# A change to a kernel

A Trainium2 kernel in raw Bass. Each change is traced through the code before it is run; then its result is given, and at the end why.

## The inputs

From the reference program:

~~~python
D_MODEL = 1024
BATCH = 1
SEQ = 1024
DEPTH = 2
GRID_W = 64
CTX_LEN = 256
EPS = 1e-6
NEG = -1e30
Q_BLOCK = 128
ROPE_DIM = 64
ROPE_THETA = 10000.0
A_HEADS = 8
A_KV_HEADS = 2
A_HEAD_DIM = ROPE_DIM
A_WINDOW = 128
B_HEADS = 4
B_HEAD_DIM = ROPE_DIM
C_HEADS = 4
C_Q_RANK = 256
C_KV_RANK = 128
C_NOPE_DIM = 128
C_ROPE_DIM = ROPE_DIM
C_V_DIM = 128
D_HEADS = 8
D_HEAD_DIM = 64
D_WIN_ROWS = 8
D_WIN_COLS = 16
MIX_EVEN = A_HEADS * A_HEAD_DIM + B_HEADS * 2 * B_HEAD_DIM
MIX_ODD = C_HEADS * C_V_DIM + D_HEADS * D_HEAD_DIM
EVEN_SPLITS = (A_HEADS * A_HEAD_DIM, A_KV_HEADS * A_HEAD_DIM, A_KV_HEADS * A_HEAD_DIM, B_HEADS * 2 * B_HEAD_DIM, B_HEADS * 2 * B_HEAD_DIM, B_HEADS * 2 * B_HEAD_DIM, MIX_EVEN)
ODD_SPLITS = (C_Q_RANK, C_KV_RANK, C_ROPE_DIM, D_HEADS * D_HEAD_DIM, D_HEADS * D_HEAD_DIM, D_HEADS * D_HEAD_DIM, MIX_ODD)
IN_EVEN = sum(EVEN_SPLITS)
IN_ODD = sum(ODD_SPLITS)
DEPTH_2 = 1
PLE_DIM = 256
HEAD_DIM = 64
ATTN_WIDTH = D_MODEL // 2
SSM_GROUP = 16
def setup_inputs(seed=0):
    out = dict(first_inputs(seed))
    for name, value in second_inputs(seed + 1).items():
        if name != "x":
            out[name + "_2"] = value
    return out
def setup_inputs(seed=0):
    import zlib
    import numpy as np
    out = dict(_drawn_inputs(seed))
    spreads = {}
    factors = {'ev_norm_g': 8.0,
     'ev_b_ada': 3.395,
     'ev_a_sink': 8.0,
     'ev_b_lambda': 8.0,
     'ev_b_subln_g': 8.0,
     'od_norm_g': 8.0,
     'od_b_ada': 4.978,
     'od_c_q_norm_g': 8.0,
     'od_c_kv_norm_g': 8.0,
     'od_d_rpb': 8.0,
     'final_norm_g': 3.056,
     'mix_norm_2': 8.0,
     'q_norm_2': 8.0,
     'k_norm_2': 8.0,
     'lambda_re_2': 64.0,
     'lambda_im_2': 55.016,
     'log_dt_2': 57.976,
     'b_re_2': 64.0,
     'b_im_2': 64.0,
     'c_re_2': 64.0,
     'c_im_2': 64.0,
     'b_glu_2': 40.836,
     'ple_norm_2': 64.0,
     'p_2': 2.893,
     'w_ple_gate_2': 4.329,
     'w_ple_proj_2': 2.895}
    for name, (base, spread) in spreads.items():
        noise = np.random.default_rng([zlib.crc32(name.encode()), seed]).standard_normal(out[name].shape)
        drawn = base * np.exp(spread * noise) if base else spread * noise
        out[name] = jnp.asarray(drawn.astype(out[name].dtype))
    for name, factor in factors.items():
        out[name] = (out[name] * factor).astype(out[name].dtype)
    return out
~~~

## The kernel

This version passes the check below. Parts that the changes do not touch are left out, as marked.

~~~python
import math
from contextlib import ExitStack
import numpy as np
import concourse.bass as bass
from concourse import mybir
F32 = mybir.dt.float32
ACT = mybir.ActivationFunctionType
ALU = mybir.AluOpType
AX_X = mybir.AxisListType.X
P = 128
D = 1024
KC = D // P
S = 1024
# ... lines 14 to 43 left out
    mult = dilated_multiplicity(delta)
# ... lines 45 to 87 left out
def build(nc, io, out):
    x, ctx_in = io["x"][0], io["ctx"][0]
    ctx = ExitStack()
    with ctx:
        def sb(name, n, dt=F32):
            return ctx.enter_context(nc.sbuf_tensor(name, [P, n], dt))
        def sem(name):
            return ctx.enter_context(nc.semaphore(name))
        dram = lambda name, shape: nc.dram_tensor(name, shape, F32, kind="Internal").ap()
        x_mid = dram("x_mid", [S + L, D])
        x_out = dram("x_out", [S, D])
        x_mix = dram("x_mix", [S, D])
        y_window = dram("y_window", [P, 4, S + L])
        inverse_window = dram("inverse_window", [8, S + L])
        y_even = dram("y_even", [S + L, D])
        y_grid = dram("y_grid", [P, 4, S])
        inverse_grid = dram("inverse_grid", [8, S])
# ... lines 105 to 111 stand in the diff
        end_weights = dram("end_weights", [P, 4096])
        out_weights = dram("out_weights", [2, P, 2304])
        rotations = dram("rotations", [P, 4096])
        toeplitz = dram("toeplitz", [16, 32, P])
        rpb_table = dram("rpb_table", [8, 8, 31, 24])
        hT = sb("hT", KC * (S + L))
        RQ = sb("RQ", 16384)
        RW = sb("RW", 2 * 4096)
        RP = sb("RP", 7168)
        RX = sb("RX", 3 * 1024)
# ... lines 122 to 131 left out
        hT3 = hT[:, :].rearrange("p (k t) -> p k t", k=KC)
# ... lines 133 to 207 left out
        s_bglu = sem("glu_bias_loaded")
        s_wglu = sem("glu_weights_loaded")
# ... lines 210 to 216 stand in the diff
        s_yglu = sem("ssm_output_ready")
        s_yssm = sem("ssm_output_stored")
# ... lines 219 to 222 left out
        s_pw = sem("embedding_weights_loaded")
# ... lines 224 to 264 left out
        def new_weights(src, k, ncols, slot=None):
            if slot is None:
                slot = (len(slot_weights[0]) + len(slot_weights[1])) % 2
            before = slot_weights[slot][-1] if slot_weights[slot] else None
            weights.append({"src": src, "k": k, "c": ncols, "last": None, "slot": slot, "loads": 1,
                            "before": before, "nth": len(slot_weights[slot])})
            slot_weights[slot].append(len(weights) - 1)
            return len(weights) - 1
        def kview(ap):
            return ap.rearrange("(k p) c -> p k c", p=P)
        def w_buf(n):
            w = weights[n]
            o, home = (w["slot"] % 2 * 4096, RW) if w["slot"] < 2 else ((w["slot"] - 2) * 4096, RQ)
            return home[:, o:o + w["k"] * w["c"]].rearrange("p (k c) -> p k c", k=w["k"])
        def wait_weights(eng, n):
            eng.wait_ge(s_w[weights[n]["slot"]], 16 * weights[n]["loads"] * (weights[n]["nth"] + 1))
# ... lines 281 to 284 left out
        def plan_ada_chunk(a):
            j = len(a["w"]) + (0 if a["part"] == "cols" else 4)
            step = {"n": None, "fill": None, "turned": []}
            if len(a["w"]) < a["chunks"]:
                first = a["layer"] == 0 and a["part"] == "cols"
                n = new_weights(kview(a["w_ada"][:, j * 512:(j + 1) * 512]), KC, 512, slot=2 + j if first else None)
# ... lines 291 to 305 left out
        def plan_groups(tiles, gain, modulated, by_columns=False):
# ... lines 307 to 309 left out
                g = {"tiles": tiles[at:at + n], "first": xn_count[0] + at, "after": None, "gain": gain, "mod": modulated,
                     "j": 1 if tiles[at] >= NT else 0, "by_columns": by_columns, "fills": [None] * KC, "planned": 0, "side": None}
# ... lines 312 to 336 left out
        def plan_proj(src, k, ncols, kind, tiles, dst, side="dve", turns=0, lhs=None, gain=None, y=None, turned_by=None,
                      back=False, hooks=None, jobs={}, needs={}, w=None, beside=None, beside_at={}, ahead=None, ahead_at=None,
                      absorb_at={}):
# ... lines 340 to 364 left out
                r["tiles"].append(j)
# ... lines 366 to 382 left out
        def new_columns(w, pieces):
            seven_slabs[0] += 1
            return {"n": None, "w": w, "pieces": pieces, "ready": 4 * seven_slabs[0]}
# ... lines 386 to 423 left out
        def plan_seven(kind, src, tiles, dst, plain, pieces, sums_at, first_at, y=None, gain=None, back=False, turned_by=None, ahead=(),
                       ahead_sums=None, in_classes=False):
# ... lines 426 to 445 left out
                r["tiles"].append(j)
# ... lines 447 to 462 left out
                r["tiles"] += [a, b]
            if kind == "gate":
                y_free[first:] = [(s_stage, j["st"] + 1) for j in r["tiles"]]
# ... lines 466 to 468 left out
        def plan_across(src, dst, columns, sums_at, first_at, y, inverse, context, back, ahead=()):
# ... lines 470 to 652 left out
                r["tiles"].append({"t": t, "m": [None, None], "x": new_x(), "xn": xn_count[0] + i, "rq": None, "rq2": None, "at": i,
                                   "turned": None})
            def turn_later(i):
                r["tiles"][i]["turned"] = turn.new("act")
# ... lines 657 to 663 left out
                pair = {"at": p, "tiles": r["tiles"][2 * p:2 * p + 2], "quads": [None, None]}
                r["pairs_out"].append(pair)
                for name in ("rq", "rq2") if kind == "final" else ("rq",):
                    for j in pair["tiles"]:
# ... lines 668 to 673 left out
                        for i, j in enumerate(pair["tiles"]):
# ... lines 675 to 708 left out
            r["tiles"] = [{"t": t, "m": main.new("dve"), "hook": None, "jobs": jobs.get(t, []), "now": now.get(t, []),
                           "needs": {4: gs[1], 8: gs[2]}.get(t)} for t in tiles]
            for j in r["tiles"]:
# ... lines 712 to 714 left out
                    r["tiles"][i]["f"] = turn.new("act")
                    r["tiles"][i]["st"] = new_stage(r["tiles"][i]["f"])
# ... lines 717 to 735 left out
            return local + [{"at": at, "k0": S, "w": L, "add": None}], tiles
# ... lines 737 to 764 left out
        at = lambda home, *cs: [home[:, c:c + 1024] for c in cs]
        columns = [at(RQ, 10240, 11264, 12288, 13312), at(RQ, 14336, 15360) + at(RX, 0, 1024)]
# ... lines 767 to 819 left out
        columns = [[RQ[:, 9216 + 1024 * i:10240 + 1024 * i] for i in range(4)],
                   [RQ[:, 13312 + 1024 * i:14336 + 1024 * i] for i in range(3)] + [RP[:, 6144:7168]]]
        stages.append(plan_crossed([kview(wo[:, 448:960]), kview(wo[:, 960:1472])], [qdT, kdT], columns,
                                   [RP[:, c:c + 2048] for c in (0, 2048, 4096, 0)], RS[:, 768:1024]))
        stages.append(plan_seven("copy", kview(wo[:, 1472:1984]), with_ctx, vd, 2,
                                 [RP[:, 4096 + 1024 * i:5120 + 1024 * i] for i in range(3)], RP[:, 0:4096], RS[:, 768:1024]))
# ... lines 826 to 844 left out
        at = lambda home, *cs: [home[:, c:c + 1024] for c in cs]
        columns = [at(RX, 0, 1024) + at(RQ, 12288, 13312), at(RQ, 14336, 8192, 9216, 11264)]
        stages.append(plan_seven("gate", kview(wo[:, 1984:2496]), tokens, yT2[:, 0:4, :], 2, at(RQ, 8192, 9216, 11264),
                                 *gate_homes, (y_odd, 0), back=True))
        stages.append(plan_across(kview(wo[:, 2496:3008]), yT2[:, 4:8, :], columns, *gate_homes, y_grid, inverse_grid, False, True))
        out_pieces = [[RQ[:, c:c + 1024] for c in cs] for cs in ((8192, 9216, 11264), (12288, 13312, 14336))]
        out_groups = [((2, 1, 0), 0, 2), ((2, 1, 1), 0, 2), ((2, 1, 2), 0, 2), ((3, 0, 2), 0, 2)]
        stages.append(plan_out_pairs(io["od_w_out"][0], tokens, yT2, x_mid, x_out, "final", 2, False, out_groups,
# ... lines 853 to 860 left out
        stages += [prep,
                   plan_proj(kview(w2[:, 1024:1536]), KC, 512, "copy", tokens[:4], vl, side="act",
                             jobs=turns_mix, needs={0: gs[0]}),
                   plan_proj(kview(w2[:, 2048:2560]), KC, 512, "ssm_in", tokens, u_ssm, side="act", lhs="h8",
                             hooks={1: "c", 2: "end", 5: "toeplitz"}, needs={0: gs[1]}),
                   ]
        stages[-2]["tiles"][2]["turned_behind"] = (1, 3, 5, 7)
        stages[-2]["tiles"][3]["turned_behind"] = (0, 2, 4, 6)
        mask_dilated = RM[:, 0:832]
        far_values = [[RX[:, 512 * i:512 * i + 512] for i in range(4)],
                      [RX[:, 2048:2560], RX[:, 2560:3072], RP[:, 3072:3584], RP[:, 3584:4096]]]
# ... lines 872 to 878 left out
                pieces = [{"at": 0, "k0": P * key_tiles[0], "w": w, "far": far, "add": mask_dilated[:, end - w:end]}]
# ... lines 880 to 884 left out
        stages += [plan_seven(kind, kview(w2[:, c:c + 512]), ts, dst_j, 0, homes[j % 2], RP[:, 0:4096], YR[:, 0:256],
# ... lines 886 to 894 left out
        ssm = {"kind": "ssm", "gates": [], "attention": [], "send": [], "quads": []}
        gate_w = [new_weights(kview(w2[:, c:c + 512]), KC, 512) for c in (2560, 1536)]
        def plan_gate():
            n = len(ssm["gates"])
# ... lines 899 to 906 stand in the diff
            view = home.rearrange("p (i k t) -> p i k t", i=4, k=4)
            gate_rows.append(new_rows(None, *block, [view[:, i] for i in range(4)]))
            gate_rows[-1]["n"] = gate_w[1]
        def plan_gate_quad(g, b):
            q = new_quad(token_columns[g], gate_rows[1 - b])
            weights[gate_w[1]]["last"] = q["p3"]
            q["halves"] = []
            for j in (1, 0):
                n = len(ssm["gates"])
                e = {"n": n, "w": gate_w[1], "a": n - 8, "b": 2 * b + j, "tok": slice(512 * g, 512 * g + 512)}
                ssm["attention"].append(e)
                ssm["gates"].append(e)
                q["halves"].append(e)
            ssm["quads"].append(q)
# ... lines 921 to 936 left out
        ssm["columns"], ssm["rows"] = token_columns, gate_rows
# ... lines 938 to 940 left out
        gated_columns = RQ[:, 4096:8192].rearrange("p (k t) -> p k t", k=4)
        def product_of(i):
            return gated_columns[:, :, P * i:P * i + P], product_turned(i)
# ... lines 944 to 946 left out
        mix_pieces = [[hT3[:, 4 * j:4 * j + 4, 512 + 256 * i:768 + 256 * i] for i in range(3)] for j in range(2)]
        mix_groups = [((2, 0, 2), 0, 2), ((2, 1, 0), 0, 2), ((2, 1, 2), 0, 2), ((3, 0, 0), 0, 2)]
        stages.append(plan_out_pairs(io["w_out_2"][0], tokens, None, x_out, x_mix, "plain", 3, False, mix_groups,
                                     mix_pieces, last_sums_at))
        gs = stages[-1]["groups"]
        out_mix = stages[-1]
        ple = {"kind": "ple", "w": [], "tiles": [], "pairs_ple": [], "slabs": [], "order": []}
        for j in range(2):
            n = new_weights(kview(io["w_ple_gate_2"][0][:, 512 * j:512 * j + 512]), KC, 512)
# ... lines 956 to 958 left out
        ple["tiles"] = [{"t": t, "x": new_x(), "fg": [None, None], "fp": [None, None], "jobs": [[], []]} for t in tokens]
        for p in range(4):
            pair = {"at": p, "tiles": ple["tiles"][2 * p:2 * p + 2], "quads": [None, None]}
            ple["pairs_ple"].append(pair)
            if p:
                pair["rows"] = new_rows(hT3, 2 * p, 2 * p + 1, last_sums_at(p))
            for c in range(2):
                if p == 0:
                    for i, j in enumerate(pair["tiles"]):
# ... lines 968 to 972 left out
                else:
                    pair["quads"][c] = new_quad(ple["slabs"][c], pair["rows"])
                    for i in (1, 0):
                        pair["tiles"][i]["fp"][c] = main.new("dve")
# ... lines 977 to 981 left out
        for i, st in enumerate(stages):
# ... lines 983 to 985 left out
        def xn_slot(i):
            return RP[:, (i % 7) * 1024:(i % 7 + 1) * 1024]
# ... lines 988 to 990 left out
            if i < out_even["tiles"][0]["x"]:
# ... lines 992 to 1027 left out
        w_proj = RQ[:, 10240:12288].rearrange("p (k c) -> p k c", k=2)
# ... lines 1029 to 1035 left out
                    for j in s["tiles"]:
# ... lines 1037 to 1050 left out
        last_norm = all_stages[1]["tiles"][-1]["xn"]
        row_m = RM[:, 0:1024]
        bank_o = psum[:, 7, :]
        def pair_turned(c):
            return RP[:, 5120 + c % 4 * 512:5632 + c % 4 * 512]
        def turned_diff(u, ch):
            if ch["home"]:
                return RS[:, 512 + 256 * (u["at"] % 2):768 + 256 * (u["at"] % 2)]
            return RP[:, 5120 + 1024 * (u["at"] % 2):6144 + 1024 * (u["at"] % 2)]
# ... lines 1060 to 1062 left out
        def turned_half(ch, half):
            at = 5120 + ch["c"] % 4 * 512
            v = RP[:, at:at + P * len(ch["tiles"])].rearrange("p (i q) -> p i q", q=P)
# ... lines 1066 to 1083 left out
        def normed_out(g, k, src):
            t0, n = g["tiles"][0] * P, len(g["tiles"]) * P
            if not g["by_columns"] or t0 >= S:
                return hT3[:, k, t0:t0 + n], src
            o = hT3[:, k, 0:S].rearrange("p (b r c) -> p r b c", b=8, r=16)[:, t0 // 64:(t0 + n) // 64]
# ... lines 1089 to 1094 left out
        end_turned = RP[:, 0:4096].rearrange("p (r j n) -> p r j n", r=16, j=2)
        ca = [v.rearrange("p (r t c) -> p r t c", r=16, t=9) for v in (RQ[:, 8192:10496], RP[:, 4096:6400])]
# ... lines 1097 to 1099 left out
        rot_made = [RP[:, 2048 * i:2048 * i + 2048].rearrange("p (r m) -> p r m", r=16) for i in range(2)]
# ... lines 1101 to 1103 left out
        vst = [v.rearrange("p (r m) -> p r m", r=16) for v in (RX[:, 0:2048], RP[:, 4096:6144])]
        xst = [RQ[:, 12288 + 2048 * i:14336 + 2048 * i].rearrange("p (r m) -> p r m", r=16) for i in range(2)]
# ... lines 1106 to 1112 stand in the diff
            return RQ[:, 12288 + 512 * (i % 2):12800 + 512 * (i % 2)]
        def y_tile(i):
# ... lines 1115 to 1131 left out
        def _(sp):
            row = lambda ap, n: ap.rearrange("(a n) -> a n", a=1).broadcast_to([P, n])
            for n in range(n_weights):
# ... lines 1135 to 1154 left out
                if n == even_cols["w"][3]:
                    sp.dma_start(w_buf(f)[:, 4:KC, :], weights[f]["src"][:, 4:KC, :]).then_inc(s_w[weights[f]["slot"]], 16)
                if n in even_cols["w"]:
                    for i in range(2):
                        sp.dma_start(w_buf(n)[:, :, 256 * i:256 * i + 256], w["src"][:, :, i, :]).then_inc(s_w[w["slot"]], 16)
                elif n != f:
                    sp.dma_start(w_buf(n), w["src"]).then_inc(s_w[w["slot"]], 16)
# ... lines 1162 to 1166 left out
                j = ple["tiles"][i]
# ... lines 1168 to 1171 left out
                sp.wait_ge(s_final[r], 32 * len(range(r, len(ple["tiles"]), 4)))
        @block.gpsimd
        def _(gp):
            xs_stored = [0, 0, 0, 0]
            def load_x(j, src, need_xn=None):
                s = j["x"] % 4
                if xs_stored[s]:
                    gp.wait_ge(s_xs[s], xs_stored[s])
                gp.dma_start(x_slot(j["x"]), src).then_inc(s_x[s], 16)
# ... lines 1181 to 1184 left out
            def load_y_and_gate(j):
                i, t = j["at"], j["t"]
                rows = slice(t * P, (t + 1) * P)
                if i >= 3:
                    turn.wait_full(gp, out_mix["tiles"][i - 3]["turned"])
                n = t
                gp.wait_ge(s_gstore[n % 3], 16 * (n // 3 + 1))
                gp.dma_start(y_tile(i), y_ssm[rows, :]).then_inc(s_yg[i % 3], 16)
                gp.dma_start(gate_tile(i), gate_2[rows, :]).then_inc(s_yg[i % 3], 16)
# ... lines 1194 to 1212 left out
            for si, st in enumerate(stages):
                k = st["kind"]
                if k == "norm":
                    for j in st["tiles"]:
# ... lines 1217 to 1233 left out
                elif k == "ssm_prep":
                    turn.wait_drained(gp, prep["wt"][-1])
                    gp.dma_start(end_weights, RP[:, 0:4096]).then_inc(s_kept[0], 16)
                    gp.wait_ge(s_ca, 1)
                    gp.dma_start(out_weights[0], RQ[:, 8192:10496]).then_inc(s_kept[1], 16)
                    gp.dma_start(out_weights[1], RP[:, 4096:6400]).then_inc(s_kept[1], 16)
# ... lines 1240 to 1243 left out
                    for i in [q["rows"]["after"] for q in dilated_queries["seven"][:2]]:
                        gp.dma_start(rotations[:, 2048 * i:2048 * i + 2048], RP[:, 2048 * i:2048 * i + 2048]).then_inc(s_kept[3 + i], 16)
# ... lines 1246 to 1250 left out
                        gp.wait_ge(s_xn, out_odd["tiles"][-1]["xn"] + 1)
# ... lines 1252 to 1283 left out
                        gp.tensor_scalar(slots[:, 2 * (u["at"] % 3):2 * (u["at"] % 3) + 2, u["w"]],
                                         sink[:, 2 * u["hp"]:2 * u["hp"] + 2], 1.0, None, ALU.mult).then_inc(s_sink, 1)
# ... lines 1286 to 1348 left out
                elif k == "gate":
                    for j in st["tiles"]:
# ... lines 1351 to 1355 left out
                        gp.dma_start(RP[:, 512 * (g % 4):512 * (g % 4) + 512],
# ... lines 1357 to 1359 left out
                elif k in ("gated", "final", "plain"):
# ... lines 1361 to 1372 left out
                    if k == "final":
                        main.wait_drained(gp, att_grid["inverses"])
# ... lines 1375 to 1386 stand in the diff
                        if i >= 1 and i + 3 < len(ts):
                            gp.wait_ge(s_xn, ts[i - 1]["xn"] + 1)
                            load_x(ts[i + 3], src_of(ts[i + 3]))
                        if st["gated_here"] and i == 1:
                            load_y_and_gate(ts[7])
                elif k == "ssm":
# ... lines 1393 to 1399 left out
                    gp.memset(RP[:, 0:4096], 0.0).then_inc(s_loc0, 1)
# ... lines 1401 to 1408 left out
                    def attention_step(ins):
                        products[0] += 1
                        ins.then_inc(s_att_step, 1)
                        gp.wait_ge(s_att_step, products[0])
                    def load_attention(e):
                        i = e["a"] % 2
                        gp.dma_start(att_y[i], y_dil[:, e["b"], e["tok"]]).then_inc(s_att[i], 16)
                        for lane in range(2):
                            head = 2 * e["b"] + lane
                            gp.dma_start(att_inverse[i][64 * lane:64 * lane + 64, :],
                                         inverse_dil[head:head + 1, e["tok"]].broadcast_to([64, 512])).then_inc(s_att[i], 16)
                    def store_gate(e):
                        n, a, slot = e["n"], e["a"], stage_slot(e["n"])
                        if a is None:
                            main.wait_drained(gp, e["m"])
                            gp.dma_start(gate_2[e["t"] * P:(e["t"] + 1) * P, :], slot).then_inc(s_gstore[n % 3], 16)
                            return
                        y = att_y[a % 2]
# ... lines 1427 to 1438 stand in the diff
                    load_attention(st["attention"][1])
                    for e in st["gates"][:8]:
                        store_gate(e)
                    gp.wait_ge(s_ssm, 1)
                    gp.dma_start(wglu, kview(io["w_glu_2"][0])).then_inc(s_wglu, 16)
                    for e in st["gates"][8:12]:
# ... lines 1445 to 1460 stand in the diff
                    for i, j in enumerate(ts):
                        if i < 4:
                            gp.wait_ge(s_xn, out_mix["tiles"][4 + i]["xn"] + 1)
                        else:
                            gp.wait_ge(s_final[i % 4], 32 * (i // 4))
                        load_x(j, x_mix[j["t"] * P:(j["t"] + 1) * P, :])
        @block.tensor
        def _(pe):
            def lhs_of(kind, t, k):
                if kind == "h":
                    return hT3[:, k, t * P:(t + 1) * P]
                if kind == "h8":
                    return hT3[:, k, t:S:8]
# ... lines 1474 to 1483 left out
                    for i in range(len(g["tiles"])):
# ... lines 1485 to 1531 left out
                    last = pe.transpose(turn.bank(f)[:, b * P:(b + 1) * P], y_tile(j["at"])[:, P * b:P * b + P], ident[:, :])
# ... lines 1533 to 1573 left out
                main.wait_drained(pe, latent_in["tiles"][3]["absorb"][-1])
# ... lines 1575 to 1680 left out
                for j in st["tiles"][:4]:
# ... lines 1682 to 1686 left out
                    for j in st["tiles"][:2]:
# ... lines 1688 to 1691 left out
                    for j in st["tiles"][2:4]:
# ... lines 1693 to 1697 left out
                for j in st["tiles"]:
# ... lines 1699 to 1704 left out
                        turns = [(st["tiles"][i], None) for i in j["now"]] + [(None, job) for job in j["jobs"]]
# ... lines 1706 to 1723 left out
            for si, st in enumerate(stages):
# ... lines 1725 to 1729 left out
                    unturned = (st, st["tiles"][-1])
                    later += [(turn, j["f"]) for j in st["tiles"][-2:]] + [(main, st["tiles"][-1]["m"])]
                elif k in ("gated", "final", "plain"):
                    pending += later
                    later.clear()
                    ts = st["tiles"]
                    def turn_embedding(k, half, f):
                        pe.wait_ge(s_p, 16)
                        turn.wait_free(pe, f)
                        for q in range(4):
                            last = pe.transpose(turn.bank(f)[:, q * P:(q + 1) * P],
# ... lines 1741 to 1747 stand in the diff
                        for c in range(2):
                            if pair["at"]:
# ... lines 1750 to 1752 left out
                                    turn_groups(st["jobs"].get((pair["at"], c, spot), []))
                                if st["gated_here"] and c == 0:
# ... lines 1755 to 1761 stand in the diff
                            ahead = 0
                            if c == 0 and k in gated_until:
                                for i, j in enumerate(pair["tiles"]):
# ... lines 1765 to 1770 left out
                            for i, j in enumerate(pair["tiles"]):
                                f = j["m"][c]
                                if st["gated_here"]:
# ... lines 1774 to 1792 left out
                elif k == "crossed":
                    settle()
                    wait_weights(pe, st["w"][1])
                    for b, f in enumerate(st["context"]):
                        main.wait_free(pe, f)
                        for kk in range(KC):
                            last = pe.matmul(main.bank(f)[:, 0:L], w_buf(st["w"][1])[:, kk, b * P:(b + 1) * P], hT3[:, kk, S:S + L],
# ... lines 1800 to 1802 left out
                    for q in st["quads"]:
                        seven_products(q, lambda spot: None)
                    later += [(main, st["context"][2]), (main, st["quads"][-1]["p3"])]
                elif k == "across":
                    settle()
                    wait_weights(pe, st["w"])
                    for b, f in list(enumerate(st["context"]))[st["ahead"]:]:
                        main.wait_free(pe, f)
                        for kk in range(KC):
                            last = pe.matmul(main.bank(f)[:, 0:L], w_buf(st["w"])[:, kk, b * P:(b + 1) * P], hT3[:, kk, S:S + L],
# ... lines 1813 to 1815 left out
                    for i, q in enumerate(st["quads"]):
# ... lines 1817 to 1822 left out
                elif k == "direct":
                    settle()
                    n = st["w"]
                    main.wait_drained(pe, latent_in["tiles"][5]["absorb"][-1])
                    src = {"h": hT3, "cq": cqT, "ckv": ckvT}[st["rhs"]]
# ... lines 1828 to 1882 left out
                            turn.wait_drained(pe, st["tiles"][3 if k == "kv_window" else 0]["f"])
                            unit_scores(j["ahead"], j["ahead"]["pieces"], (0, 1))
                    if k == "latent_in":
                        pending.append((turn, st["tiles"][-3]["f"]))
# ... lines 1887 to 1920 left out
                        fs = [(main, st["tiles"][-1]["m"])]
# ... lines 1922 to 1924 left out
                        copied += fs[:-1] + [(main, st["tiles"][-1]["beside"][-1]["m"])]
# ... lines 1926 to 1943 left out
                            for i, (lane, at, kt) in enumerate(ch["tiles"]):
# ... lines 1945 to 1949 left out
                                    if i == len(ch["tiles"]) - 1:
# ... lines 1951 to 1953 left out
                        for i, (lane, at, _) in enumerate(ch["tiles"]):
# ... lines 1955 to 1967 left out
                        for i, (lane, at, kt) in enumerate(ch["tiles"]):
# ... lines 1969 to 1995 left out
                            for i, (lane, at, kt) in enumerate(ch["tiles"]):
# ... lines 1997 to 2078 left out
                elif k == "ssm":
# ... lines 2080 to 2098 left out
                    gates = list(st["gates"])
# ... lines 2100 to 2162 left out
                            turn_product(out_mix["tiles"][spot - 1])
                    seven_products(st["quads"][3], product_behind)
                elif k == "ple":
                    pe.wait_ge(s_pw, 16)
                    turn.wait_drained(pe, out_mix["embedded"][1, 1])
                    wait_group(out_mix["groups"][0])
                    def embedding_product(j, c):
                        f, tok = j["fp"][c], slice(j["t"] * P, (j["t"] + 1) * P)
# ... lines 2171 to 2175 left out
                    for pair in st["pairs_ple"]:
                        if pair["at"] == 2:
                            wait_group(out_mix["groups"][1])
                        for c in range(2):
                            if pair["at"]:
                                seven_products(pair["quads"][c], lambda spot: None)
                                for j in pair["tiles"][::-1]:
# ... lines 2183 to 2185 left out
                            for j in pair["tiles"]:
                                f, tok = j["fg"][c], slice(j["t"] * P, (j["t"] + 1) * P)
# ... lines 2188 to 2306 left out
        def vector_ssm(dve, st, step, sig, drained, fence, mark, combined_weights, combined_rows, gate_quad):
# ... lines 2308 to 2311 left out
            tmp = RP[:, 6144:7168]
# ... lines 2313 to 2344 left out
            main.wait_drained(dve, st["gates"][7]["m"])
            dve.wait_ge(s_inverses["dilated"], 16)
            for i in range(4):
                combined_weights(st["columns"][0], i)
            combined_rows(st["rows"][0])
            def second_rows(spot):
# ... lines 2351 to 2361 stand in the diff
                    f = st["glu"][s]
                    main.wait_full(dve, f)
# ... lines 2364 to 2370 left out
            gate_quad(st["quads"][2], lambda spot: None)
# ... lines 2372 to 2376 left out
            gate_quad(st["quads"][3], gated_tile)
        @block.vector
        def _(dve):
# ... lines 2380 to 2438 left out
                    n = len(g["tiles"]) * P
# ... lines 2440 to 2553 left out
            def combined_weights(slab, i):
                w = slab["w"]
                b11, b12, b21, b22 = w[:, 0:4, 0:256], w[:, 0:4, 256:512], w[:, 4:8, 0:256], w[:, 4:8, 256:512]
                t1, t2, t3, t4 = weight_sums(slab)
                if i == 0:
                    if slab["n"] is not None:
                        wait_weights(dve, slab["n"])
                    last = tt(t3, b22, b12, ALU.subtract)
                elif i == 1:
                    last = tt(t2, t3, b11, ALU.add)
                elif i == 2:
                    last = tt(t4, b21, t2, ALU.subtract)
                else:
                    last = tt(t1, b12, b11, ALU.subtract)
                sig(last, s_weight_sums)
                fence()
# ... lines 2570 to 2622 left out
            def out_pairs(st, product):
                plain, ts_ = st["gated_here"], st["tiles"]
# ... lines 2625 to 2634 left out
                def rows_normed(pair):
                    for j in pair["tiles"]:
                        rq = j["rq2"] if final else j["rq"]
                        dve.wait_ge(s_rstd, rq + 1)
# ... lines 2639 to 2645 stand in the diff
                def rows_final(pair):
                    for j in pair["tiles"]:
# ... lines 2648 to 2653 left out
                    product(ts_[2])
                for p, pair in enumerate(pairs):
# ... lines 2656 to 2663 stand in the diff
                                f = j["m"][c]
                                main.wait_full(dve, f)
# ... lines 2666 to 2670 left out
                                if i == 0:
                                    for n in range(3):
                                        combined_weights(st["slabs"][c], n)
                                    if c == 0 and not plain:
                                        combined_rows(pairs[1]["rows"])
                                else:
                                    combined_weights(st["slabs"][c], 3)
                                    if c == 0 and plain:
                                        rows_combined(pairs[1])
                        else:
# ... lines 2681 to 2692 left out
                            q = pair["quads"][c]
# ... lines 2694 to 2698 left out
                    for j in pair["tiles"]:
# ... lines 2700 to 2728 left out
            def seven_sums(st, p, nxt, pieces, to_turn, g):
# ... lines 2730 to 2737 left out
                def between(spot):
# ... lines 2739 to 2742 left out
                    for s, i in pieces:
                        combined_weights(s, i)
# ... lines 2745 to 2771 left out
            for si, st in enumerate(stages):
                k = st["kind"]
                if k == "norm":
                    for j in st["tiles"][1:4:2]:
                        first_squares(j)
                    for j in st["tiles"][:4]:
# ... lines 2778 to 2787 left out
                            for j in st["tiles"][4:7]:
# ... lines 2789 to 3174 left out
                elif k == "ssm":
                    def gate_quad(q, spots):
# ... lines 3177 to 3184 stand in the diff
                        quarters(q, so_a, so_b, first_at, lambda: free(for_a), lambda: free(for_b), spots)
                        mark(s_att_sum)
                        last_quarter(q, so_a)
                        mark(s_att_sum)
                    vector_ssm(dve, st, step, sig, drained, fence, mark, combined_weights, combined_rows, gate_quad)
                elif k == "ple":
# ... lines 3191 to 3199 left out
                    for p, pair in enumerate(pairs):
                        a, b = pair["tiles"]
                        for c in range(2):
                            if p == 0:
                                for i, j in enumerate(pair["tiles"]):
# ... lines 3205 to 3207 left out
                                    if i == 0:
                                        for n in range(3):
                                            combined_weights(st["slabs"][c], n)
                                        if c == 0:
                                            combined_rows(pairs[1]["rows"])
                                    else:
                                        combined_weights(st["slabs"][c], 3)
# ... lines 3215 to 3219 left out
                            q = pair["quads"][c]
# ... lines 3221 to 3229 left out
        def _(act):
# ... lines 3231 to 3264 left out
            def turned(st, j):
# ... lines 3266 to 3268 left out
                tok = slice(t * P, (t + 1) * P)
# ... lines 3270 to 3362 left out
            for si, st in enumerate(stages):
# ... lines 3364 to 3398 left out
                elif k in ("gated", "final", "plain"):
                    if k == "gated":
                        act.wait_ge(s_mod, 3)
                    if st["gated_here"]:
                        for c in range(2):
                            for i in range(2):
                                f = st["embedded"][i, c]
                                turn.wait_full(act, f)
                                turn.consumed(fn(pT[i][:, 512 * c:512 * c + 512], turn.bank(f), ACT.Copy), f)
# ... lines 3408 to 3414 stand in the diff
                            for j in pair["tiles"]:
                                first = k == "final" and name == "rq"
                                counts[first] += 1
# ... lines 3418 to 3420 left out
                    for pair in st.get("pairs_out", [])[1:]:
                        for c in range(2):
                            f = pair["quads"][c]["p1"]
# ... lines 3424 to 3432 left out
                elif k == "crossed":
# ... lines 3434 to 3437 left out
                    for q in st["quads"]:
                        main.wait_full(act, q["p1"])
                        main.consumed(fn(st["first_at"], main.bank(q["p1"])[:, 0:256], ACT.Copy), q["p1"])
                elif k == "across":
# ... lines 3442 to 3448 left out
                    for q in st["quads"]:
# ... lines 3450 to 3674 left out
                elif k == "ssm":
# ... lines 3676 to 3678 left out
                    def gate_out():
# ... lines 3680 to 3682 left out
                        if n >= 3:
                            act.wait_ge(s_gstore[n % 3], 16 * (n // 3))
                        main.consumed(fn(stage_slot(n), main.bank(e["m"]), ACT.Silu), e["m"])
                    gates = list(st["gates"])
# ... lines 3687 to 3750 left out
~~~

## The check

Each version is built for the chip and then run in the instruction-level simulator with its race detector on. The run must end, and the outputs must be finite and agree with the reference within bounds. A version can fail by a data race, a semaphore race, a deadlock, NaN or inf, wrong values, a read of memory that it has not written, or a refusal by the build. The simulator fills memory that was never written with NaN and refuses most reads of bytes that still belong to an earlier tile.

## Change 1, to the kernel above

~~~diff
--- before.py
+++ after.py
@@ -105,7 +105,6 @@
         y_odd = dram("y_odd", [S, D])
         y_dil = dram("y_dil", [P, 4, S])
         inverse_dil = dram("inverse_dil", [8, S])
-        gated_dil = dram("gated_dil", [P, 4, 512])
         gate_2 = dram("gate_2", [S, 512])
         y_ssm = dram("y_ssm", [S, 512])
         c_ordered = dram("c_ordered", [2, 2, 8, 16, 2, 64])
@@ -210,7 +209,6 @@
         s_gstore = [sem(f"block2_gate{i}_stored") for i in range(3)]
         s_att = [sem(f"attention_columns{i}_loaded") for i in range(2)]
         s_att_step = sem("attention_columns_step")
-        s_columns = sem("gated_columns_loaded")
         s_late = sem("gated_columns_ready")
         s_att_sum = sem("attention_gate_summed")
         s_att_silu = sem("attention_gate_silu_ready")
@@ -899,8 +897,8 @@
             e = {"n": n, "w": gate_w[0], "m": main.new("act"), "a": None, "t": n}
             ssm["gates"].append(e)
             weights[e["w"]]["last"] = e["m"]
-        token_columns = [new_columns(hT3[:, :, 512 * g:512 * g + 512], [RP[:, c:c + 1024] for c in at])
-                         for g, at in enumerate(((4096, 5120, 6144), (0, 1024, 2048)))]
+        token_columns = [new_columns(hT3[:, :, 512 * g:512 * g + 512], [RP[:, c:c + 1024] for c in (4096, 5120, 6144)])
+                         for g in range(2)]
         gate_rows = []
         for b, home in ((1, gate[:, 0:2048]), (0, RQ[:, 2048:4096])):
             block = [w_buf(gate_w[1])[:, :, 256 * b + P * j:256 * b + P * j + P] for j in range(2)]
@@ -1106,7 +1104,7 @@
         locT = RP[:, 0:4096].rearrange("p (g c) -> p g c", g=32)
         ca8 = [RQ[:, 2048 * i:2048 * i + 2048].rearrange("p (r c) -> p r c", r=16) for i in range(2)]
         y_loc = RQ[:, 8192:12288].rearrange("p (s c) -> p s c", s=8)
-        glT = RQ[:, 4096:8192].rearrange("p (k t) -> p k t", k=4)
+        glT = RP[:, 0:4096].rearrange("p (k t) -> p k t", k=4)
         wglu = RX[:, 0:2048].rearrange("p (k c) -> p k c", k=4)
         b_glu = RM[:, 512:1024]
         def glu_slot(i):
@@ -1375,12 +1373,13 @@
                         gp.dma_start(row_m, io["final_norm_g"].rearrange("(a n) -> a n", a=1).broadcast_to([P, D])).then_inc(s_mask, 16)
                     ts = st["tiles"]
                     gp.wait_ge(s_xn, ts[0]["xn"])
-                    for i in range(4):
+                    for i in range(2 if st["gated_here"] else 0, 4):
                         load_x(ts[i], src_of(ts[i]))
                     for i, j in enumerate(ts):
                         if st["gated_here"] and i == 0:
-                            for n in range(3, 7):
+                            for n in range(4, 7):
                                 load_y_and_gate(ts[n])
+                            gp.dma_start(w_proj, kview(io["w_ple_proj_2"][0])).then_inc(s_pw, 16)
                         gp.wait_ge(s_res, res_seen[0] + 1)
                         res_seen[0] += 1
                         store_x(j, st["dst"][j["t"] * P:(j["t"] + 1) * P, :])
@@ -1427,12 +1426,8 @@
                         gp.wait_ge(s_att[a % 2], 48 * (a // 2 + 1))
                         attention_step(gp.tensor_tensor(y, y, att_inverse[a % 2], ALU.mult))
                         gp.wait_ge(s_att_silu, a + 1)
-                        if a < 4:
-                            attention_step(gp.tensor_tensor(slot, slot, y, ALU.mult))
-                            gp.dma_start(gated_dil[:, e["b"], :], slot).then_inc(s_gstore[n % 3], 16)
-                        else:
-                            gp.tensor_tensor(gated_columns[:, e["b"], e["tok"]], slot, y, ALU.mult).then_inc(s_late, 1)
-                            gp.wait_ge(s_late, a - 3)
+                        gp.tensor_tensor(gated_columns[:, e["b"], e["tok"]], slot, y, ALU.mult).then_inc(s_late, 1)
+                        gp.wait_ge(s_late, a + 1)
                         if a + 2 < 8:
                             load_attention(st["attention"][a + 2])
                     load_attention(st["attention"][0])
@@ -1445,16 +1440,16 @@
                         store_gate(e)
                     gp.wait_ge(s_yglu, 1)
                     gp.dma_start(y_ssm.rearrange("(m s) c -> m s c", s=8), y_loc).then_inc(s_yssm, 16)
-                    for n in (9, 10, 11):
-                        gp.wait_ge(s_gstore[n % 3], 16 * (n // 3 + 1))
-                    gp.dma_start(gated_columns[:, :, 0:512], gated_dil).then_inc(s_columns, 16)
                     gp.wait_ge(s_yssm, 16)
                     for j in out_mix["tiles"][0:3]:
                         load_y_and_gate(j)
+                    for j in out_mix["tiles"][0:2]:
+                        load_x(j, x_out[j["t"] * P:(j["t"] + 1) * P, :])
                     gp.dma_start(p_nat, io["p_2"][0, 0].rearrange("(t p) c -> p t c", p=P)).then_inc(s_p, 16)
-                    store_gate(st["gates"][12])
-                    gp.dma_start(w_proj, kview(io["w_ple_proj_2"][0])).then_inc(s_pw, 16)
-                    for e in st["gates"][13:]:
+                    for e in st["gates"][12:14]:
+                        store_gate(e)
+                    load_y_and_gate(out_mix["tiles"][3])
+                    for e in st["gates"][14:]:
                         store_gate(e)
                 elif k == "ple":
                     ts = st["tiles"]
@@ -1741,7 +1736,7 @@
                                                 p_nat[:, 4 * half + q, k * P:(k + 1) * P], ident[:, :])
                         turn.written(last)
                     if st["gated_here"]:
-                        pe.wait_ge(s_columns, 16)
+                        pe.wait_ge(s_late, 4)
                     for pair in st.get("pairs_out", []):
                         if pair["at"] == (0 if k == "final" else 1):
                             settle()
@@ -1755,7 +1750,7 @@
                                     for j in pair["tiles"]:
                                         turn.wait_drained(pe, j["turned"])
                                     if pair["at"] == 2:
-                                        pe.wait_ge(s_late, 4)
+                                        pe.wait_ge(s_late, 8)
                                 seven_products(pair["quads"][c], turn_some)
                                 continue
                             wait_weights(pe, st["w"][c])
@@ -2351,11 +2346,9 @@
                 if spot == 0:
                     combined_rows(st["rows"][1])
             gate_quad(st["quads"][0], second_rows)
-            def second_columns(spot):
-                if spot == 0:
-                    for i in range(4):
-                        combined_weights(st["columns"][1], i)
-            gate_quad(st["quads"][1], second_columns)
+            gate_quad(st["quads"][1], lambda spot: None)
+            for i in range(4):
+                combined_weights(st["columns"][1], i)
             dve.wait_ge(s_bglu, 16)
             for s in range(9):
                 if s < 8:
@@ -2639,7 +2632,7 @@
                         sig(ts(xn_slot(j["xn"]), x_slot(j["x"]), rstd[:, rq % 8, 0:1], None, ALU.mult), s_xn)
                 def rows_combined(pair):
                     if plain:
-                        dve.wait_ge(s_columns, 16)
+                        dve.wait_ge(s_late, 4)
                         for j in pair["tiles"]:
                             turn.wait_drained(dve, j["turned"])
                     combined_rows(pair["rows"])
@@ -2656,8 +2649,8 @@
                     a, b = pair["tiles"]
                     if plain and p == 1:
                         for i in range(3):
-                            dve.wait_ge(s_gstore[i], 16 * len(range(i, 12, 3)))
-                        dve.wait_ge(s_late, 4)
+                            dve.wait_ge(s_gstore[i], 16 * len(range(i, 8, 3)))
+                        dve.wait_ge(s_late, 8)
                     for c in range(2):
                         if p == 0:
                             for i, j in enumerate(pair["tiles"]):
@@ -3177,8 +3170,8 @@
                         (for_b, for_a), first_at = q["halves"], cos_t[:, 0:256]
                         def free(e):
                             n = e["n"]
-                            if n == 15:
-                                dve.wait_ge(s_late, 1)
+                            if n >= 11:
+                                dve.wait_ge(s_late, n - 10)
                             else:
                                 dve.wait_ge(s_gstore[n % 3], 16 * (n // 3))
                         so_a, so_b = stage_slot(for_a["n"]), stage_slot(for_b["n"])
@@ -3408,7 +3401,7 @@
                                 if c == 0:
                                     product_out(st["tiles"][2 + i])
                         for i in range(3):
-                            act.wait_ge(s_gstore[i], 16 * len(range(i, 12, 3)))
+                            act.wait_ge(s_gstore[i], 16 * len(range(i, 8, 3)))
                         act.wait_ge(s_late, 4)
                     def out_rows(pair):
                         for name in ("rq", "rq2") if k == "final" else ("rq",):
~~~

### Trace

**Step 1. The hunks, in order.**
- `gated_dil` (DRAM) is removed.
- `s_columns` is removed.
- Both `token_columns` slabs now use RP[4096:7168]. The second used RP[0:3072].
- `glT` moves from RQ[4096:8192] to RP[0:4096].
- gpsimd, out stage: the first loop loads only x tiles 2 and 3, y/gate loads start at 4, and the `w_proj` load moves here.
- `store_gate`: all eight attention halves multiply into `gated_columns` and raise `s_late`, so it now ends at 8.
- gpsimd, ssm stage: the column reload and its three waits go. x tiles 0 and 1 load after `s_yssm`. y/gate tile 3 loads between gates 13 and 14.
- PE: `s_columns` becomes `s_late` 4, and pair 2 waits for 8.
- DVE: the second column sums come after quad 1. `rows_combined` waits for `s_late` 4, and p == 1 waits for gstore over n < 8 and `s_late` 8. `free` uses `n - 10` for n >= 11.
- ACT: the gstore range shrinks to n < 8, and `act.wait_ge(s_late, 4)` stays.

**Step 2. `s_late` values.** Attention half a is gate n = a + 8. `gp.tensor_tensor(gated_columns[...], slot, y, ALU.mult).then_inc(s_late, 1)` then `gp.wait_ge(s_late, a + 1)` gives 1 for n=8, 4 for n=11, 5 for n=12 and 8 for n=15. One engine raises it and waits every time, so each level has one meaning.

**Step 3. Stage slot reuse.** The `n % 3` semaphores point to three slots. The wait for n=8 is gstore[2] >= 32 (n=2,5). For n=9 it is gstore[0] >= 48 (n=0,3,6), and for n=10 gstore[1] >= 48 (n=1,4,7). For n=11 it is `s_late` 1 (n=8), for n=12 2 (n=9), for n=14 4 (n=11), and for n=15 5 (n=12). Each names the previous user n-3. The gstore totals are 48, 48 and 32, equal to 16 times `len(range(i, 8, 3))` = 3, 3, 2. No wait exceeds its total.

**Step 4. Does the gpsimd order deadlock?** Tile 3's load waits for `out_mix["tiles"][0]["turned"]`, which PE transposes behind quad 3 (`turn_product(out_mix["tiles"][spot - 1])`). Quad 3 is n=14,15 and needs `s_late` 4 and 5. Level 5 is n=12, which gpsimd handles before that load. Gates 14 and 15 feed nothing that tile 0 needs. Tiles 4, 5 and 6 need tiles 1, 2 and 3 turned, and all of those are loaded by then. No cycle shows.

**Step 5. Are the second column sums safe over the first?** They write RP[4096:7168], which PE reads in quads 0 and 1. DVE reaches them after `gate_quad(st["quads"][1], ...)`, whose last quarter drains the quad's products. Matmuls complete in program order per the Trainium skill's TensorE page, so the reads of the old sums are over. The new sums then share RP[6144:7168] with `tmp = RP[:, 6144:7168]`. The glu loop's inner lines (2364 to 2370) are left out, so a use of `tmp` there is not visible.

**Step 6. `glT` in RP[0:4096].** It shares bytes with `locT`. The writer lines and the PE schedule are left out. The second columns no longer live there, so that overlap is gone. RQ[4096:8192] now belongs to `gated_columns` alone among the printed ssm names: `ca8` ends at 4096 and `y_loc` starts at 8192.

**Step 7. Early x loads.** x tiles 0 and 1 load after `s_yglu` and `s_yssm`. `wglu` occupies RX[0:2048] and its readers precede `s_yglu`. The body of `x_slot` is left out. `w_proj` (RQ[10240:12288]) follows `s_yssm`, so `y_loc` has been read out.

**Step 8. Readers of `gated_columns`.** Pairs 0 and 1 cover tokens 0 to 511, written by a=0..3, and the wait is 4. Pair 2 covers tokens from 512, written by a=4..7, and the wait is 8. Both levels match.

**Step 9. What does ACT's wait still cover?** Before the change, ACT waited for gstore over n < 12 and `s_late` 4. Then `s_late` 4 was a=7, n=15, so together they meant that every gate had been consumed. DVE had the same pair at p == 1, guarding reuse of the gate buffers. DVE's became n < 8 with 8. ACT's became n < 8 with 4, which is only n=11. Gates n=12..15 are therefore uncovered on ACT. Their slots and the `att_y` buffers may still be read by `gp.tensor_tensor(..., slot, y, ...)`.

**Step 10. Does something else order ACT after gate 15?** After the wait, ACT handles `out_rows` and, for pair 1 on, `main.wait_full(act, f)` on `p1` followed by a copy. PE's `p1` of pair 1 needs `s_late` 4 and tiles 2 and 3 turned. DVE issues `rows_combined(pairs[1])` inside p == 0, ahead of its own wait for 8. Tile 3's y/gate load precedes gate 14. PE waits for 8 only at `pair["at"] == 2`.

**Step 11. Could the x loads order it?** They used to: every `load_x` of this stage followed gate 15 on gpsimd. Tiles 0 and 1 now load before gate 12, so pair 0 can run without gates 14 and 15. That closure is lost. The exact ACT destination (lines 3424 to 3432) is left out. The wait it had, identical to DVE's, marks the gate buffers as what it reuses.

**Step 12. Operands.** The gpsimd multiply reads and writes SBUF only, as n=12..15 already did. No new space is taken.

**Step 13. Weighing.** Counts, slot reuse and queue order hold. The one mismatch is `act.wait_ge(s_late, 4)`, whose level halved in meaning while its DVE twin moved to 8, with the indirect x ordering removed as well. The forecast is a data race between an ACT write in the output stage and gpsimd's reads for the last gates. It stays uncertain because the destination is not printed.

Verdict before the run: it fails with a data race (chance of passing: 42 in 100).

### Result

The version passed the check.

## Why change 1 passed

A near version deadlocked:

~~~text
DeadlockException: Deadlock detected!
simulate(): machine quiescent with 5 timeline(s) still parked — deadlock:
  Core 0: ACT is stuck at I-24583 (EventSemaphore, just before kernel.py:3418): block2_gate0_stored (Sem198) is 48 and must be >= 64. Everything found on this core that adds to it has run; PL I-891 (DMACopy, kernel.py:1423) is the last in program order.
  Core 0: SP is stuck at I-168 (DMACopy, kernel.py:1159): main_full (Sem100) is 1440 and must be >= 1471. PE I-13657 (Matmult, kernel.py:1507) would add 1, but comes 8 instructions after I-13648, where PE is stuck; 99 more instructions would add to it.
[cut]
~~~

From that version to this one:

~~~diff
--- before.py
+++ after.py
@@ -1751,5 +1751,5 @@
                                         turn.wait_drained(pe, j["turned"])
                                     if pair["at"] == 2:
-                                        pe.wait_ge(s_late, 4)
+                                        pe.wait_ge(s_late, 8)
                                 seven_products(pair["quads"][c], turn_some)
                                 continue
@@ -3402,5 +3402,5 @@
                                     product_out(st["tiles"][2 + i])
                         for i in range(3):
-                            act.wait_ge(s_gstore[i], 16 * len(range(i, 12, 3)))
+                            act.wait_ge(s_gstore[i], 16 * len(range(i, 8, 3)))
                         act.wait_ge(s_late, 4)
                     def out_rows(pair):
~~~

The change removes four of the twelve increments of the gate-store semaphores. `store_gate` used to send halves a = 0..3 (n = 8..11) out by a DMA that raised `s_gstore[n % 3]`. Now every half raises `s_late`. Only n = 0..7 store, so the totals are 48, 48 and 32. Any wait that still counted n < 12 would ask for 64, 64 and 64.

Of the waits at that count, gpsimd's three before the column reload are removed with it, DVE's in `free` for n = 12, 13 and 14 become waits on `s_late`, and two remain: DVE before its second pair, and ACT after the embedding copies. Both now read `16 * len(range(i, 8, 3))`. The near version kept `range(i, 12, 3)` on ACT. Its message shows exactly this: `block2_gate0_stored` is 48 and must be >= 64, and everything that adds to it has run. The other parked engine that is printed, SP on `main_full`, is likely downstream. The rule comes from the code and the message: a wait level must not exceed the increments that remain.

The near version also differed in PE's `pe.wait_ge(s_late, 4)` before pair 2. Level 4 now means only a = 3, while that pair reads columns from a = 4..7, so 8 names the right producer. Level 4 alone was not run. DVE's own wait for 8 would likely order much of it anyway.

On a chip. No chip run of this version is shown, and a pass in the simulator leaves that open.

The trace in hindsight. Steps 9, 11 and 13 went wrong. They took `act.wait_ge(s_late, 4)` for a guard over all gate buffers because the old level meant a = 7, and because DVE's twin moved to 8. No printed ACT write to a gate slot or to `att_y` after that wait was found, so the forecast did not name a second access. A wait's former meaning is not evidence of a present conflict.

Step 11 also overstated the lost order. Only x tiles 0 and 1 load early. `for i in range(2 if st["gated_here"] else 0, 4)` still loads tiles 2 and 3 after gate 15, and ACT's printed loop runs over `pairs_out[1:]`, which starts with those tiles. This orders work that needs their x, though not necessarily the first `p1` copy.

Step 3 was right: recounted, the totals 48, 48 and 32 meet each `range(i, 8, 3)` level. It closed the risk on which the near version hung, and Step 8 closed PE's level. The last step should have weighed those closings above an unlocated write.

To carry over. When a change moves some producers from one semaphore to another, recount every wait on both against the remaining increments and what each level now means. Forecast a race from a weakened wait only after naming both accesses.
